# A change to a kernel

A Trainium2 kernel in Tile for eight cores. Each change is traced through the code before it is run; then its result is given, and at the end why.

## The inputs

From the reference program:

~~~python
D_MODEL = 1024
BATCH = 1
SEQ = 1024
DEPTH = 1
N_MIXERS = 2
MLSTM_HEADS = 4
MLSTM_DQK = D_MODEL // (2 * MLSTM_HEADS)
MLSTM_DV = D_MODEL // MLSTM_HEADS
MLSTM_QK = MLSTM_HEADS * MLSTM_DQK
MLSTM_V = MLSTM_HEADS * MLSTM_DV
MLSTM_IN = 2 * MLSTM_QK + 2 * MLSTM_V + 2 * MLSTM_HEADS
CHUNK = 64
SCONV_WIDTH = D_MODEL
CONV_K = 3
D_FF = 2816
EPS = 1e-6
kernel_name = "xlstm_shortconv_convffn_hybrid"
_drawn_inputs = setup_float32
def setup_float32(seed: int = 0) -> dict:
    key = jax.random.key(0)
    ks = jax.random.split(key, 24)
    f32 = jnp.float32
    def nrm(k, shape, scale):
        return jax.random.normal(k, shape, f32) * scale
    def gain(k, shape):
        return 1.0 + 0.02 * jax.random.normal(k, shape, f32)
    b_i = 0.1 * jax.random.normal(ks[3], (MLSTM_HEADS,), f32)
    b_f = 3.0 + 0.5 * jax.random.normal(ks[4], (MLSTM_HEADS,), f32)
    return {
        "x": jax.random.normal(ks[0], (BATCH, SEQ, D_MODEL), f32),
        "l0_norm_mix": gain(ks[1], (D_MODEL,)),
        "l0_mlstm_w_in": nrm(ks[2], (D_MODEL, MLSTM_IN), D_MODEL ** -0.5),
        "l0_mlstm_b_gates": jnp.concatenate([b_i, b_f]),
        "l0_mlstm_head_norm": gain(ks[5], (MLSTM_HEADS, MLSTM_DV)),
        "l0_mlstm_w_out": nrm(ks[6], (MLSTM_V, D_MODEL), MLSTM_V ** -0.5),
        "l0_norm_ffn": gain(ks[7], (D_MODEL,)),
        "l0_ffn_w_up": nrm(ks[8], (D_MODEL, 2 * D_FF), D_MODEL ** -0.5),
        "l0_ffn_conv_w": nrm(ks[9], (CONV_K, 2 * D_FF), CONV_K ** -0.5),
        "l0_ffn_conv_b": nrm(ks[10], (2 * D_FF,), 0.02),
        "l0_ffn_w_down": nrm(ks[11], (D_FF, D_MODEL), D_FF ** -0.5),
        "l1_norm_mix": gain(ks[12], (D_MODEL,)),
        "l1_sconv_w_in": nrm(ks[13], (D_MODEL, 3 * SCONV_WIDTH), D_MODEL ** -0.5),
        "l1_sconv_conv_w": nrm(ks[14], (CONV_K, SCONV_WIDTH), CONV_K ** -0.5),
        "l1_sconv_conv_b": nrm(ks[15], (SCONV_WIDTH,), 0.02),
        "l1_sconv_w_out": nrm(ks[16], (SCONV_WIDTH, D_MODEL), SCONV_WIDTH ** -0.5),
        "l1_norm_ffn": gain(ks[17], (D_MODEL,)),
        "l1_ffn_w_up": nrm(ks[18], (D_MODEL, 2 * D_FF), D_MODEL ** -0.5),
        "l1_ffn_conv_w": nrm(ks[19], (CONV_K, 2 * D_FF), CONV_K ** -0.5),
        "l1_ffn_conv_b": nrm(ks[20], (2 * D_FF,), 0.02),
        "l1_ffn_w_down": nrm(ks[21], (D_FF, D_MODEL), D_FF ** -0.5),
        "final_norm": gain(ks[22], (D_MODEL,)),
    }
def setup_float32(seed=0):
    import zlib
    import numpy as np
    out = dict(_drawn_inputs(seed))
    spreads = {}
    factors = {'l0_mlstm_head_norm': 5.104,
     'l0_norm_ffn': 4.199,
     'l0_ffn_conv_b': 4.31,
     'final_norm': 2.818}
    for name, (base, spread) in spreads.items():
        noise = np.random.default_rng([zlib.crc32(name.encode()), seed]).standard_normal(out[name].shape)
        drawn = base * np.exp(spread * noise) if base else spread * noise
        out[name] = __import__('jax').numpy.asarray(drawn.astype(out[name].dtype))
    for name, factor in factors.items():
        out[name] = (out[name] * factor).astype(out[name].dtype)
    return out
def setup_inputs():
    return {k: jnp.asarray(v).astype(jnp.bfloat16) for k, v in setup_float32(0).items()}
~~~

## The kernel

This version passes the check below.

~~~python
from concourse import mybir, bass
from concourse.libnrt import PhysicalAddress, get_dma_mask_from_physical, logical_to_physical_core_id
from concourse.masks import make_identity
BF = mybir.dt.bfloat16
F32 = mybir.dt.float32
ALU = mybir.AluOpType
ACT = mybir.ActivationFunctionType
EPS = 1e-6
FF = 2816
Q = FF // 4
def input_shard_spec():
    quarter = ("core_b", "hbm")
    return {"x": (None, "core_a", None), "l0_mlstm_head_norm": (quarter, None)}
def _arms(tc):
    for arm in tc.SwitchCoreId([mybir.EngineType.Pool], n=512):
        lg = arm.logical
        base = lg - lg % 8
        phys = [logical_to_physical_core_id(base + r, arm.node_id_4, trn_type="TRN2") for r in range(8)]
        yield lg % 8, phys
def _send(tc, cc, sem, plan):
    for r, phys in _arms(tc):
        todo = plan(r)
        taken = 0
        transfers = []
        for dst_rank, n_eng, pieces in todo:
            legal = get_dma_mask_from_physical(phys[r], phys[dst_rank]) & ~taken
            engines = [e for e in range(16) if legal >> e & 1][:n_eng]
            assert len(engines) == n_eng
            mask = sum(1 << e for e in engines)
            taken |= mask
            pa = PhysicalAddress.from_phys(phys[dst_rank])
            transfers.append(bass.RemoteDMATransfer(
                dma_engine_mask=mask,
                pieces=[([src], [bass.Dst(dst, rid=pa.rid, pnc=pa.pnc, write_sem=sem.sem)]) for src, dst in pieces],
            ))
        if transfers:
            cc.remote_dma_fused(transfers)
def kernel(tc, ins, outs):
    nc = tc.nc
    out = outs[0]
    x = ins["x"]
    w_in = ins["l0_mlstm_w_in"]
    w_up = ins["l0_ffn_w_up"]
    w_down = ins["l0_ffn_w_down"]
    V, S, G, T, Y = nc.vector, nc.scalar, nc.gpsimd, nc.tensor, nc.sync
    with (
        tc.sbuf_pool(name="const", bufs=1) as cp,
        tc.sbuf_pool(name="work", bufs=2) as wk,
        tc.psum_pool(name="ps", bufs=8) as pp,
    ):
        def ps(name="ps"):
            return pp.tile([128, 512], F32, name=name, tag="ps")
        xr = cp.tile([128, 4, 1024], BF, name="xr", tag="A1")
        nhalf = cp.tile([128, 4], F32, name="nhalf")
        V.memset(nhalf[:], -0.5)
        rq = cp.tile([128, 8], F32, name="rq")
        grw = cp.tile([8, 128], BF, name="grw")
        S.dma_start(out=grw[:], in_=ins["l0_norm_mix"].rearrange("(k p) -> k p", p=128))
        S.activation(rq[0:1, 0:1], nhalf[0:1, 0:1], ACT.Softplus)
        for a in range(4):
            Y.dma_start(out=xr[:, a, :], in_=x[0, a * 128:(a + 1) * 128, :])
        wv = w_in.rearrange("(k p) c -> p k c", p=128)
        wg = cp.tile([128, 8, 8], BF, name="wg")
        Y.dma_start(out=wg[:], in_=wv[:, :, 3072:3080])
        hq = nc.sync.partition_id() % 4
        pidv = nc.vector.partition_id()
        hv = pidv % 4
        def rsqrt(dst, src, n):
            V.tensor_scalar(out=dst, in0=src, scalar1=EPS, scalar2=None, op0=ALU.add)
            G.tensor_tensor(out=dst, in0=dst, in1=nhalf[0:n, 0:dst.shape[1]], op=ALU.pow)
        stR = cp.tile([128, 260], BF, name="stR")
        hsR = [cp.tile([128, 4, 2, 64], BF, name=f"hsR{j}") for j in range(2)]
        x2R = [cp.tile([128, 4, 8, 64], BF, name=f"x2R{j}") for j in range(2)]
        haR = cp.tile([128, 16], BF, name="haR")
        acR = [cp.tile([128, 22, 64 + 2 * j], BF, name=f"acR{j}") for j in range(2)]
        gaR = [cp.tile([128, 4, 1024], BF, name=f"gaR{j}") for j in range(2)]
        gaX = cp.tile([2, 1024], BF, name="gaX")
        shared = [gaX[:], stR[:], haR[:]] + [t[:] for t in hsR + x2R + acR + gaR]
        idb = cp.tile([128, 128], BF, name="idb")
        make_identity(nc, idb[:])
        idf = cp.tile([128, 128], F32, name="idf")
        make_identity(nc, idf[:])
        onesf = cp.tile([128, 128], F32, name="onesf")
        V.memset(onesf[:], 1.0)
        onesn = cp.tile([128, 128], BF, name="onesn")
        V.memset(onesn[:], 1.0 / 1024.0)
        zrow = cp.tile([128, 512], BF, name="zrow")
        V.memset(zrow[:], 0.0)
        triu = cp.tile([128, 128], F32, name="triu")
        G.affine_select(out=triu[:], in_=onesf[:], pattern=[[1, 128]], compare_op=ALU.is_ge, fill=0.0, base=0, channel_multiplier=-1)
        nflag = cp.tile([128, 8], F32, name="nflag")
        V.memset(nflag[:, 0:4], 0.0)
        V.memset(nflag[:, 4:8], 1.0)
        flag = cp.tile([128, 1], F32, name="flag")
        V.tensor_copy(flag[:], nflag[:, bass.ds(pidv, 1)])
        wkv = cp.tile([128, 8, 384], BF, name="wkv", tag="A3")
        for lo in (0, 4):
            k = slice(lo, lo + 4)
            Y.dma_start(out=wkv[:, k, 0:128], in_=wv[:, k, bass.ds(hq * 128 + 512, 128)])
            Y.dma_start(out=wkv[:, k, 128:384], in_=wv[:, k, bass.ds(hq * 256 + 1024, 256)])
        bgb = cp.tile([128, 8], BF, name="bgb")
        Y.dma_start(out=bgb[:], in_=ins["l0_mlstm_b_gates"][:].partition_broadcast(128))
        wq = cp.tile([128, 8, 128], BF, name="wq", tag="A6")
        Y.dma_start(out=wq[:], in_=wv[:, :, bass.ds(hq * 128, 128)])
        wo = cp.tile([128, 8, 256], BF, name="wo", tag="A5")
        for lo in (0, 4):
            k = slice(lo, lo + 4)
            Y.dma_start(out=wo[:, k, :], in_=wv[:, k, bass.ds(hq * 256 + 2048, 256)])
        hnb = cp.tile([128, 256], BF, name="hnb")
        Y.dma_start(out=hnb[:], in_=ins["l0_mlstm_head_norm"][0].partition_broadcast(128))
        xo = cp.tile([64, 2, 1024], BF, name="xo")
        for j in range(2):
            Y.dma_start(out=xo[:, j, :], in_=x[0, bass.ds(hq * 64 + j * 256, 64), :])
        wout = cp.tile([128, 8, 1024], BF, name="wout", tag="A7")
        for k in range(8):
            Y.dma_start(out=wout[:, k, :], in_=ins["l0_mlstm_w_out"][k * 128:(k + 1) * 128, :])
        grf = cp.tile([16, 128], BF, name="grf")
        Y.dma_start(out=grf[0:8, :], in_=ins["l0_norm_ffn"].rearrange("(k p) -> k p", p=128))
        Y.dma_start(out=grf[8:16, :], in_=ins["final_norm"].rearrange("(k p) -> k p", p=128))
        wup = cp.tile([128, 8, 2 * Q], BF, name="wup")
        uv = w_up.rearrange("(k p) c -> p k c", p=128)
        def load_up(lo, gate):
            V.tensor_copy(wup[0:1, lo:lo + 4, 0:769:768], gate.rearrange("p (k c) -> p k c", k=4))
            for k in range(lo, lo + 4):
                Y.dma_start(out=wup[:, k, 0:Q], in_=uv[:, k, bass.ds(hq * Q, Q)])
                Y.dma_start(out=wup[:, k, Q + 64:2 * Q], in_=uv[:, k, bass.ds(hq * Q + FF, 640)])
            if lo == 0:
                Y.dma_start(out=wup[:, :, Q:Q + 64], in_=uv[:, :, bass.ds(hq * Q + (FF + 640), 64)])
        cw = cp.tile([44, 128], BF, name="cw")
        cwd = ins["l0_ffn_conv_w"].rearrange("t (g c) -> t g c", g=2)
        cbd = ins["l0_ffn_conv_b"].rearrange("(g c) -> g c", g=2)
        for g in range(2):
            for t in range(4):
                src = cwd[t, g] if t < 3 else cbd[g]
                Y.dma_start(out=cw[t * 10 + g * 5:t * 10 + g * 5 + 5, :], in_=src[bass.ds(hq * Q, 640)].rearrange("(i c) -> i c", c=128))
            Y.dma_start(out=cw[40:43, g * 64:g * 64 + 64], in_=cwd[:, g, bass.ds(hq * Q + 640, 64)])
            Y.dma_start(out=cw[43:44, g * 64:g * 64 + 64], in_=cbd[g:g + 1, bass.ds(hq * Q + 640, 64)])
        wdn = cp.tile([128, 22, 1024], BF, name="wdn")
        def load_down(hs, gate):
            V.tensor_copy(wdn[0:1, hs[0] * 5:hs[-1] * 5 + 5, 0:1], gate[:, 0:5 * len(hs)].unsqueeze(2))
            for h in hs:
                for i in range(5):
                    Y.dma_start(out=wdn[:, h * 5 + i, :], in_=w_down[h * Q + i * 128:h * Q + i * 128 + 128, :])
                p0 = (h % 2) * 64
                Y.dma_start(out=wdn[p0:p0 + 64, 20 + h // 2, :], in_=w_down[h * Q + 640:h * Q + 704, :])
        with tc.collective(replica_groups=[list(range(8))], shared_outs=shared, sems=16) as cc, tc.manual_schedule():
            sems = list(cc.sems)
            def warm(n):
                wp = ps("wp")
                for _ in range(n):
                    T.matmul(wp[:], lhsT=zrow[:, 0:128], rhs=zrow[:], start=True, stop=True)
            warm(5)
            gps = pp.tile([128, 8], BF, name="gps", tag="ps")
            T.transpose(gps[:], grw[:], idb[0:8, 0:8])
            gcol = cp.tile([128, 24], F32, name="gcol")
            V.tensor_copy(gcol[:, 0:8], gps[:])
            hn5 = cp.tile([128, 256], BF, name="hn5")
            onec = cp.tile([128, 1], BF, name="onec")
            V.memset(onec[:], 1.0)
            st = cp.tile([128, 260], BF, name="st")
            V.memset(st[:, 257:258], 0.0)
            lf = cp.tile([128, 5], F32, name="lf")
            V.memset(lf[:, 4:5], 0.0)
            lfp = cp.tile([128, 5], F32, name="lfp")
            V.memset(lfp[:, 0:1], 0.0)
            ssq = cp.tile([128, 4], F32, name="ssq")
            xg = cp.tile([128, 8, 512], BF, name="xg", tag="A2")
            gz = pp.tile([128, 4, 8], F32, name="gz", tag="ps")
            def blk(a):
                return slice(a * 128, a * 128 + 128)
            def gate_proj(a):
                for k in range(8):
                    T.matmul(gz[:, a, :], lhsT=xg[:, k, blk(a)], rhs=wg[:, k, :], start=(k == 0), stop=(k == 7))
            vau = cp.tile([128, 4, 256], BF, name="vau")
            kr = cp.tile([128, 4, 128], BF, name="kr")
            pks = {}
            def kv(a, ks):
                if a not in pks:
                    pks[a] = ps("pk")
                for k in ks:
                    T.matmul(pks[a][:, 0:384], lhsT=xg[:, k, blk(a)], rhs=wkv[:, k, :], start=(k == 0), stop=(k == 7))
            def kr_ev(a):
                V.tensor_scalar(out=kr[:, a, :], in0=pks[a][:, 0:128], scalar1=r[:, a:a + 1], scalar2=None, op0=ALU.mult)
            def v_ev(a):
                S.activation(vau[:, a, :], pks[a][:, 128:384], ACT.Copy, scale=r[:, a:a + 1])
            for a in range(4):
                junk = wk.tile([128, 1024], BF, name="junk", tag="junk", bufs=1)
                S.activation(junk[:], xr[:, a, :], ACT.Square, scale=1.0 / 32.0, accum_out=ssq[:, a:a + 1])
                pt = pp.tile([128, 8, 128], BF, name="pt", tag="ps")
                pt3 = pt
                if a == 3:
                    pt3 = pp.tile([128, 8, 128], BF, name="pt", tag="ps")
                for k in range(8):
                    T.transpose((pt if k < 5 else pt3)[:, k, :], xr[:, a, k * 128:(k + 1) * 128], idb[:])
                nv = 8 if a < 3 else 5
                if a == 2:
                    r = cp.tile([128, 4], F32, name="r")
                    rsqrt(r[:, 0:3], ssq[:, 0:3], 128)
                if a == 3:
                    rsqrt(r[:, 3:4], ssq[:, 3:4], 128)
                V.tensor_tensor(out=xg[:, 0:nv, blk(a)], in0=pt[:, 0:nv], in1=gcol[:, 0:nv].unsqueeze(2).to_broadcast([128, nv, 128]), op=ALU.mult)
                for k in range(nv, 8):
                    S.activation(xg[:, k, blk(a)], pt3[:, k, :], ACT.Copy, scale=gcol[:, k:k + 1])
                if a > 1:
                    gate_proj(a - 2)
                    if a == 2:
                        warm(2)
            for g in gaR + [gaX]:
                G.memset(g[:], 0.0)
            kv(0, range(0, 4))
            gate_proj(2)
            kv(1, range(0, 4))
            gate_proj(3)
            kv(0, range(4, 8))
            full = range(8)
            bgf = cp.tile([128, 8], F32, name="bgf")
            V.tensor_copy(bgf[:], bgb[:])
            zb = cp.tile([128, 4, 8], F32, name="zb")
            V.tensor_tensor(out=zb[:], in0=gz[:], in1=r[:].unsqueeze(2).to_broadcast([128, 4, 8]), op=ALU.mult)
            z2 = cp.tile([128, 4, 2], F32, name="z2")
            V.tensor_tensor(
                out=z2[:].unsqueeze(3), in0=zb[:].rearrange("p a (g h) -> p a g h", g=2)[:, :, :, bass.ds(hv, 1)],
                in1=bgf[:].rearrange("p (g h) -> p g h", g=2)[:, :, bass.ds(hv, 1)].unsqueeze(1).to_broadcast([128, 4, 2, 1]), op=ALU.add)
            li = z2[:, :, 0:1]
            S.activation(lf[:, 0:4].unsqueeze(2), z2[:, :, 1:2], ACT.Softplus, scale=-1.0)
            S.activation(rq[0:1, 0:1], nhalf[0:1, 0:1], ACT.Exp)
            V.tensor_tensor_scan(out=lfp[:, 1:5], data0=zrow[:, 0:4], data1=lf[:, 0:4], initial=0.0, op0=ALU.add, op1=ALU.add)
            kv(1, range(4, 6))
            bps = ps("bps")
            T.matmul(bps[:, 0:5], lhsT=triu[:], rhs=lf[:], start=True, stop=False)
            T.matmul(bps[:, 0:5], lhsT=onesf[:], rhs=lfp[:], start=False, stop=True)
            kv(1, range(6, 8))
            nb = cp.tile([128, 5], F32, name="nb")
            V.tensor_copy(nb[:], bps[:, 0:5])
            gs = cp.tile([128, 4], F32, name="gs")
            V.tensor_tensor(out=gs[:].unsqueeze(2), in0=li, in1=nb[:, 0:4].unsqueeze(2), op=ALU.add)
            gbc = ps("gbc")
            for c in range(4):
                T.matmul(gbc[:, blk(c)], lhsT=gs[:, c:c + 1].to_broadcast([128, 128]), rhs=idf[:], start=True, stop=True)
            kv(2, full)
            kr_ev(0)
            v_ev(0)
            kr_ev(1)
            v_ev(1)
            mbc = cp.tile([128, 512], F32, name="mbc", tag="A4")
            V.tensor_tensor_scan(out=mbc[:], data0=zrow[:], data1=gbc[:], initial=-3.0e38, op0=ALU.add, op1=ALU.max)
            mx = cp.tile([128, 2], F32, name="mx")
            V.tensor_scalar(out=mx[:, 0:1], in0=mbc[:, 511:512], scalar1=0.0, scalar2=None, op0=ALU.max)
            V.tensor_scalar(out=mx[:, 1:2], in0=mx[:, 0:1], scalar1=-1.0, scalar2=None, op0=ALU.mult)
            v_ev(2)
            ws = cp.tile([128, 4], F32, name="ws")
            S.activation(ws[:], gs[:], ACT.Exp, bias=mx[:, 1:2])
            rws = cp.tile([128, 4], F32, name="rws")
            V.tensor_tensor(out=st[:, 258:260].bitcast(F32), in0=mx[:, 0:1], in1=nb[:, 4:5], op=ALU.subtract)
            V.tensor_tensor(out=rws[:], in0=r[:], in1=ws[:], op=ALU.mult)
            kw = cp.tile([128, 4, 128], BF, name="kw")
            def weigh(c):
                V.tensor_scalar(out=kw[:, c, :], in0=pks[c][:, 0:128], scalar1=rws[:, c:c + 1], scalar2=None, op0=ALU.mult)
            dms = {}
            def decay1(c):
                lo = max(256, c * 128)
                n = 512 - lo
                dm = cp.tile([128, n], BF, name=f"dm1{c}")
                S.activation(dm[:], mbc[:, lo:lo + n], ACT.Exp, bias=gs[:, c:c + 1], scale=-1.0)
                if c >= 2:
                    G.affine_select(out=dm[:, 0:128], in_=dm[:, 0:128], pattern=[[1, 128]], compare_op=ALU.is_ge, fill=0.0, base=0, channel_multiplier=-1)
                dms[1, c] = (dm, lo, n)
            def decay(j):
                t0 = j * 256
                for c in range(2 * j + 2):
                    lo = max(t0, c * 128)
                    n = t0 + 256 - lo
                    dm = cp.tile([128, n], BF, name=f"dm{j}{c}")
                    S.activation(dm[:], mbc[:, lo:lo + n], ACT.Exp, bias=gs[:, c:c + 1], scale=-1.0)
                    if c >= 2 * j:
                        G.affine_select(out=dm[:, 0:128], in_=dm[:, 0:128], pattern=[[1, 128]], compare_op=ALU.is_ge, fill=0.0, base=0, channel_multiplier=-1)
                    dms[j, c] = (dm, lo, n)
            kv(3, full)
            weigh(0)
            weigh(1)
            weigh(2)
            v_ev(3)
            weigh(3)
            kr_ev(2)
            kr_ev(3)
            qT = cp.tile([128, 512], BF, name="qT")
            pqs = {}
            def queries(v, ks=full):
                if v not in pqs:
                    pqs[v] = ps("pq")
                pq = pqs[v]
                h2 = slice(v * 256, v * 256 + 256)
                for k in ks:
                    T.matmul(pq[:, 0:256], lhsT=wq[:, k, :], rhs=xg[:, k, h2], start=(k == 0), stop=(k == 7))
            def q_ev(v, eng):
                eng(qT[:, v * 256:v * 256 + 256], pqs[v][:, 0:256])
            queries(0, range(0, 4))
            stp = ps("stp")
            for c in range(4):
                T.matmul(stp[:, 0:256], lhsT=kw[:, c, :], rhs=vau[:, c, :], start=(c == 0), stop=(c == 3))
            for c in range(4):
                T.matmul(stp[:, 256:257], lhsT=kw[:, c, :], rhs=onec[:], start=(c == 0), stop=(c == 3))
            queries(0, range(4, 8))
            S.copy(st[:, 0:257], stp[:, 0:257])
            _send(tc, cc, sems[0], lambda q: [((q + 4) % 8, 8, [(st[:], stR[:])])])
            kT = cp.tile([128, 512], BF, name="kT")
            pkt = pp.tile([128, 512], BF, name="pkt", tag="ps")
            for a in range(4):
                T.transpose(pkt[:, blk(a)], kr[:, a, :], idb[:])
            mcp = ps("mcp")
            mcol = cp.tile([128, 4], F32, name="mcol")
            for a in range(2):
                T.matmul(mcp[:, a:a + 1], lhsT=mbc[0:1, blk(a)], rhs=onesf[0:1, 0:1], start=True, stop=True)
            q_ev(0, V.tensor_copy)
            S.copy(kT[:], pkt[:])
            decay(0)
            load_up(0, st[0:1, 0:8])
            hsT = [cp.tile([128, 4, 2, 64], BF, name=f"hsT{j}") for j in range(2)]
            og = cp.tile([128, 4, 256], BF, name="og")
            pT = {}
            nqs = {}
            scs = []
            for j in range(2):
                scs.append(cp.tile([128, 16], F32, name=f"sc{j}"))
            sps = {}
            def scores(j):
                for c in range(2 * j + 2):
                    dm, lo, n = dms[j, c]
                    if c % 2 == 0:
                        sp2 = ps("sp")
                    sps[j, c] = sp2[:, (c % 2) * 256:(c % 2) * 256 + n]
                    T.matmul(sps[j, c], lhsT=kT[:, blk(c)], rhs=qT[:, lo:lo + n], start=True, stop=True)
            def scores_ev(j, c):
                dm, lo, n = dms[j, c]
                p = cp.tile([128, n], BF, name=f"pT{j}{c}")
                V.tensor_tensor(out=p[:], in0=sps[j, c], in1=dm[:], op=ALU.mult)
                pT[j, c] = (p, lo)
            ths = {}
            def ogate(a):
                po = ps("po")
                for k in range(8):
                    T.matmul(po[:, 0:256], lhsT=xg[:, k, blk(a)], rhs=wo[:, k, :], start=(k == 0), stop=(k == 7))
                def ev():
                    th = wk.tile([128, 256], BF, name="th", tag="th", bufs=4)
                    S.activation(th[:], po[:, 0:256], ACT.Tanh, scale=rq[:, 4 + a:5 + a])
                    ths[a] = th
                return ev
            def ogate_ev(a):
                V.scalar_tensor_tensor(out=og[:, a, :], in0=ths[a][:], scalar=1.0, in1=hn5[:], op0=ALU.add, op1=ALU.mult)
            dns = {}
            def nq_new(a):
                if a % 2 == 0:
                    dns[a // 2] = pp.tile([128, 4], F32, name="dn", tag="ps")
                nqs[a] = ps("nq")
            def intra(a):
                j, u = a // 2, a % 2
                if a not in nqs:
                    nq_new(a)
                for c in range(a + 1):
                    p, lo = pT[j, c]
                    T.matmul(nqs[a][:, 0:256], lhsT=p[:, a * 128 - lo:a * 128 - lo + 128], rhs=vau[:, c, :], start=(c == 0), stop=(c == a))
                for c in range(a + 1):
                    p, lo = pT[j, c]
                    T.matmul(dns[j][:, u:u + 1], lhsT=p[:, a * 128 - lo:a * 128 - lo + 128], rhs=onec[:], start=(c == 0), stop=(c == a))
            def inter(a):
                j, u = a // 2, a % 2
                if a not in nqs:
                    nq_new(a)
                T.matmul(nqs[a][:, 256:512], lhsT=qT[:, blk(a)], rhs=cin[:, 0:256], start=True, stop=True)
                T.matmul(dns[j][:, 2 + u:3 + u], lhsT=qT[:, blk(a)], rhs=cin[:, 256:257], start=True, stop=True)
            hh = {}
            tms = {}
            def mix_tm(a):
                tms[a] = wk.tile([128, 256], F32, name="tm", tag="tm")
                S.activation(tms[a][:], nqs[a][:, 256:512], ACT.Copy, scale=ab[:, 4 + a:5 + a])
            def mix_h(a):
                sc = scs[a // 2]
                u = a % 2
                hh[a] = wk.tile([128, 256], F32, name="hs", tag="hs", bufs=4)
                V.scalar_tensor_tensor(out=hh[a][:], in0=nqs[a][:, 0:256], scalar=ab[:, a:a + 1], in1=tms[a][:], op0=ALU.mult, op1=ALU.add)
                jk = wk.tile([128, 256], BF, name="jk", tag="jk")
                S.activation(jk[:], hh[a][:], ACT.Square, scale=1.0 / 16.0, accum_out=sc[:, 10 + u:11 + u])
            def mix_dn(j):
                sc = scs[j]
                al, be = ab[:, 2 * j:2 * j + 2], ab[:, 4 + 2 * j:6 + 2 * j]
                V.tensor_tensor(out=sc[:, 0:2], in0=dns[j][:, 0:2], in1=al, op=ALU.mult)
                V.tensor_tensor(out=sc[:, 2:4], in0=dns[j][:, 2:4], in1=be, op=ALU.mult)
                V.tensor_tensor(out=sc[:, 0:2], in0=sc[:, 0:2], in1=sc[:, 2:4], op=ALU.add)
            def mix_den(j):
                sc = scs[j]
                G.tensor_scalar(out=sc[:, 2:4], in0=sc[:, 0:2], scalar1=EPS, scalar2=None, op0=ALU.mult)
                G.tensor_tensor(out=sc[:, 4:6], in0=sc[:, 0:2], in1=sc[:, 2:4], op=ALU.mult)
            def mix_pow(j, u):
                sc = scs[j]
                a = 2 * j + u
                V.tensor_scalar(out=sc[:, 8 + u:9 + u], in0=sc[:, 4 + u:5 + u], scalar1=em2[:, a:a + 1], scalar2=sc[:, 10 + u:11 + u], op0=ALU.max, op1=ALU.add)
                G.tensor_tensor(out=sc[:, 14 + u:15 + u], in0=sc[:, 8 + u:9 + u], in1=nhalf[:, 0:1], op=ALU.pow)
            tps = {}
            hgs = {}
            def gated(j, u):
                sc = scs[j]
                hg = wk.tile([128, 256], BF, name="hg", tag="hg")
                V.scalar_tensor_tensor(out=hg[:], in0=hh[2 * j + u][:], scalar=sc[:, 14 + u:15 + u], in1=og[:, 2 * j + u, :], op0=ALU.mult, op1=ALU.mult)
                hgs[j, u] = hg
            def heads(j):
                for u in range(2):
                    tp = pp.tile([128, 2, 128], BF, name="tp", tag="ps")
                    for v in range(2):
                        T.transpose(tp[:, v, :], hgs[j, u][:, v * 128:(v + 1) * 128], idb[:])
                    src = tp[:].rearrange("p v (q t) -> p q v t", q=2)
                    if u == 0:
                        S.copy(hsT[j][:, 0:2], src)
                    else:
                        V.tensor_copy(hsT[j][:, 2:4], src)
                _send(tc, cc, sems[1 + j], lambda q, j=j: [
                    ((q // 4) * 4 + (q + i) % 4, 4, [(hsT[j][:, (q + i) % 4], hsR[j][:, q % 4])]) for i in range(4)])
            x2t = cp.tile([128, 1040], F32, name="x2t", tag="A3")
            x2 = [x2t[:, 0:512].rearrange("p (d t) -> p d t", d=8), x2t[:, 512:1040].rearrange("p (d t) -> p d t", d=8)]
            x2nt = cp.tile([128, 2, 8, 64], BF, name="x2nt", tag="A4")
            x2n = [x2nt[:, j] for j in range(2)]
            sqs, xgs, rps, r2s = {}, {}, {}, {}
            xbs = {}
            def out_proj(j, half):
                if half == 0:
                    cc.wait_inc(sems[1 + j], 16, acquire=[hsR[j][:]])
                    sqs[j] = wk.tile([128, 8, 64], BF, name="sq", tag="sq")
                    xgs[j] = wk.tile([128, 8, 64], F32, name="xgf", tag="xgf", bufs=1)
                d0, w = (0, 5) if half == 0 else (5, 3)
                xb = pp.tile([128, w, 64], F32, name="xb", tag="ps")
                xbs[j, half] = xb
                for d in range(w):
                    for k in range(8):
                        T.matmul(xb[:, d, :], lhsT=wout[:, k, (d0 + d) * 128:(d0 + d + 1) * 128], rhs=hsR[j][:, k // 2, k % 2, :], start=(k == 0), stop=(k == 7))
            def out_ev(j, half):
                d0, w = (0, 5) if half == 0 else (5, 3)
                dd = slice(d0, d0 + w)
                xb = xbs[j, half]
                V.tensor_tensor(out=x2[j][:, dd, 0:64], in0=xb[:], in1=xT[:, j, dd], op=ALU.add)
                S.activation(sqs[j][:, dd], x2[j][:, dd, 0:64], ACT.Square)
                G.tensor_tensor(out=xgs[j][:, dd], in0=x2[j][:, dd, 0:64], in1=gcol[:, 8 + d0:8 + d0 + w].unsqueeze(2).to_broadcast([128, w, 64]), op=ALU.mult)
            r2s = {}
            def ffn_norm1(j):
                rps[j] = ps("rp")
                for d in range(8):
                    T.matmul(rps[j][0:64, 0:1], lhsT=sqs[j][:, d, :], rhs=onesn[:, 0:1], start=(d == 0), stop=(d == 7))
                r2s[j] = wk.tile([64, 1], F32, name="r2", tag="r2")
                rsqrt(r2s[j][:], rps[j][0:64, 0:1], 64)
            def ffn_norm2(j):
                T.matmul(rps[j][:, 64:128], lhsT=r2s[j][:].to_broadcast([64, 128]), rhs=idf[0:64, 0:64], start=True, stop=True)
                V.tensor_tensor(out=x2n[j], in0=xgs[j][:], in1=rps[j][:, 64:128].unsqueeze(1).to_broadcast([128, 8, 64]), op=ALU.mult)
                if j == 1:
                    V.tensor_copy(hal[:], x2n[1][:, :, 62:64])
                    hal2 = hal[:].rearrange("p k t -> p (k t)")
                    _send(tc, cc, sems[5], lambda q: [
                        (4 - (q // 4) * 4 + i, 2, [(hal2, haR[:])]) for i in range(4)] if q % 4 == 3 else [])
                _send(tc, cc, sems[3 + j], lambda q: [
                    ((q // 4) * 4 + (q + i) % 4, 4, [(x2n[j], x2R[j][:, q % 4])]) for i in range(4)])
            xT = cp.tile([128, 2, 8, 64], BF, name="xT")
            def own_rows(j):
                xp = pp.tile([128, 8, 64], BF, name="xp", tag="ps")
                for k in range(8):
                    T.transpose(xp[:, k, :], xo[:, j, k * 128:(k + 1) * 128], idb[0:64, 0:64])
                return lambda: S.copy(xT[:, j], xp[:])
            scores(0)
            for a in range(2, 4):
                T.matmul(mcp[:, a:a + 1], lhsT=mbc[0:1, blk(a)], rhs=onesf[0:1, 0:1], start=True, stop=True)
            V.tensor_scalar(out=rq[:, 0:4], in0=r[:], scalar1=float(128 ** -0.5), scalar2=None, op0=ALU.mult)
            V.tensor_scalar(out=rq[:, 4:8], in0=r[:], scalar1=0.5, scalar2=None, op0=ALU.mult)
            V.tensor_scalar(out=hn5[:], in0=hnb[:], scalar1=0.5, scalar2=None, op0=ALU.mult)
            po0 = ogate(0)
            for c in range(4):
                decay1(c)
            scores_ev(0, 0)
            scores_ev(0, 1)
            V.tensor_copy(mcol[:], mcp[:, 0:4])
            intra(0)
            intra(1)
            cc.wait_inc(sems[0], 8, acquire=[stR[:]])
            cin = cp.tile([128, 257], BF, name="cin")
            m_in = cp.tile([128, 1], F32, name="m_in")
            mt = cp.tile([128, 4], F32, name="mt")
            ea = cp.tile([128, 12], F32, name="ea")
            V.tensor_tensor(out=m_in[:], in0=stR[:, 258:260].bitcast(F32), in1=flag[:], op=ALU.mult)
            V.tensor_scalar(out=mt[:], in0=mcol[:], scalar1=m_in[:], scalar2=None, op0=ALU.max)
            V.tensor_tensor(out=ea[:, 0:4], in0=mcol[:], in1=mt[:], op=ALU.subtract)
            V.tensor_scalar(out=ea[:, 4:8], in0=mt[:], scalar1=-1.0, scalar2=m_in[:], op0=ALU.mult, op1=ALU.add)
            V.scalar_tensor_tensor(out=ea[:, 8:12], in0=mt[:], scalar=-1.0, in1=nb[:, 0:4], op0=ALU.mult, op1=ALU.add)
            V.tensor_scalar(out=cin[:], in0=stR[:, 0:257], scalar1=flag[:], scalar2=None, op0=ALU.mult)
            S.activation(ea[:], ea[:], ACT.Exp)
            ab = cp.tile([128, 8], F32, name="ab")
            V.tensor_tensor(out=ab[:].rearrange("p (u c) -> p u c", u=2), in0=ea[:, 0:8].rearrange("p (u c) -> p u c", u=2), in1=rq[:, 0:4].unsqueeze(1).to_broadcast([128, 2, 4]), op=ALU.mult)
            em2 = cp.tile([128, 4], F32, name="em2")
            inter(0)
            inter(1)
            po0()
            mix_tm(0)
            mix_tm(1)
            po1 = ogate(1)
            queries(1)
            V.scalar_tensor_tensor(out=em2[:], in0=ea[:, 8:12], scalar=EPS, in1=ea[:, 8:12], op0=ALU.mult, op1=ALU.mult)
            mix_dn(0)
            mix_h(0)
            mix_h(1)
            mix_den(0)
            po1()
            q_ev(1, S.copy)
            mix_pow(0, 0)
            mix_pow(0, 1)
            ogate_ev(0)
            ogate_ev(1)
            inter(2)
            inter(3)
            scores(1)
            mix_tm(2)
            mix_tm(3)
            gated(0, 0)
            gated(0, 1)
            scores_ev(1, 0)
            heads(0)
            S.activation(rq[0:1, 0:1], nhalf[0:1, 0:1], ACT.Silu)
            load_up(4, hsT[0][0:1, 0, 0, 0:8])
            scores_ev(1, 1)
            scores_ev(1, 2)
            scores_ev(1, 3)
            intra(2)
            intra(3)
            xe0 = own_rows(0)
            xe0()
            mix_h(2)
            mix_h(3)
            mix_dn(1)
            mix_den(1)
            gps2 = pp.tile([128, 16], BF, name="gps2", tag="ps")
            T.transpose(gps2[:], grf[:], idb[0:16, 0:16])
            V.tensor_copy(gcol[:, 8:24], gps2[:])
            hal = cp.tile([128, 8, 2], BF, name="hal")
            out_proj(0, 0)
            out_ev(0, 0)
            out_proj(0, 1)
            out_ev(0, 1)
            ffn_norm1(0)
            mix_pow(1, 0)
            mix_pow(1, 1)
            po2 = ogate(2)
            po2()
            ffn_norm2(0)
            po3 = ogate(3)
            po3()
            xe1 = own_rows(1)
            ogate_ev(2)
            gated(1, 0)
            ogate_ev(3)
            gated(1, 1)
            xe1()
            heads(1)
            load_down([0, 1], hsT[1][0:1, 2, 0, 0:10])
            warm(4)
            cpp = pp.tile([128, 44], BF, name="cpp", tag="ps")
            T.transpose(cpp[:], cw[:], idb[0:44, 0:44])
            cwf = cp.tile([128, 4, 11], F32, name="cwf")
            V.tensor_copy(cwf[:, :, 0:10], cpp[:, 0:40].rearrange("p (t i) -> p t i", t=4))
            V.tensor_copy(cwf[:, :, 10:11], cpp[:, 40:44].unsqueeze(2))
            def wtile(k, i):
                c = i * 128 if i < 5 else 640 if i == 10 else 768 + (i - 5) * 128
                return wup[:, k, c:c + 128]
            pS = cp.tile([128, 11, 514], BF, name="pS", tag="A1")
            actb = cp.tile([128, 3120], BF, name="actb", tag="A2")
            act0 = actb[:, 0:1536].rearrange("p (q i t) -> p q i t", q=4, i=6)
            act1 = actb[:, 1536:3120].rearrange("p (q i t) -> p q i t", q=4, i=6)
            act = [act0, act1]
            G.memset(act1[:, 1:4, :, 64:66], 0.0)
            x2K = cp.tile([128, 8, 258], BF, name="x2K", tag="A7")
            us = {}
            def up(j, i):
                pu = ps("pu")
                n = 256 + 2 * j
                for k in range(8):
                    T.matmul(pu[:, 0:n], lhsT=wtile(k, i), rhs=x2K[:, k, :] if j else x2R[0][:, :, k, :], start=(k == 0), stop=(k == 7))
                S.copy(pS[:, i, j * 256:j * 256 + n], pu[:, 0:n])
                u = wk.tile([128, 256], BF, name="u", tag="u", bufs=12)
                S.activation(u[:], pu[:, 0:256], ACT.Identity, scale=cwf[:, 2, i:i + 1], bias=cwf[:, 3, i:i + 1])
                us[j, i] = u
            def glu(j, i):
                if i < 5:
                    gg, vv, lo = us[j, i][:], us[j, 5 + i][:], 0
                else:
                    gg, vv, lo = us[j, 10][0:64, :], us[j, 10][64:128, :], 64
                sg = wk.tile([128, 256], BF, name="sg", tag="sg", bufs=3)
                S.activation(sg[lo:128, :], gg, ACT.Silu)
                E = V if j == 1 and i == 4 else G
                E.tensor_tensor(out=act[j][lo:128, :, i, 0:64], in0=sg[lo:128, :].rearrange("p (q t) -> p q t", q=4), in1=vv.rearrange("p (q t) -> p q t", q=4), op=ALU.mult)
            def conv(j, i):
                u = us[j, i]
                lo = 2 - 2 * j
                o = j * 256 + lo - 2
                n = 256 - lo
                for t in (1, 0):
                    V.scalar_tensor_tensor(out=u[:, lo:256], in0=pS[:, i, o + t:o + t + n], scalar=cwf[:, t, i:i + 1], in1=u[:, lo:256], op0=ALU.mult, op1=ALU.add)
            hc = cp.tile([128, 11, 4], F32, name="hc")
            hd = cp.tile([128, 11, 2], F32, name="hd")
            hu = cp.tile([128, 11, 2], F32, name="hu")
            hs2 = cp.tile([128, 6, 2], F32, name="hsg")
            def tap(t):
                return cwf[:, t, :].unsqueeze(2).to_broadcast([128, 11, 2])
            def head_first():
                G.tensor_copy(hc[:, :, 2:4], pS[:, :, 0:2])
                G.tensor_tensor(out=hd[:], in0=hc[:, :, 2:4], in1=tap(2), op=ALU.mult)
                G.tensor_tensor(out=hd[:], in0=hd[:], in1=tap(3), op=ALU.add)
            def head_last():
                G.tensor_copy(hc[:, :, 0:2], pS[:, :, 512:514])
                for t in range(2):
                    G.tensor_tensor(out=hu[:], in0=hc[:, :, t:t + 2], in1=tap(t), op=ALU.mult)
                    G.tensor_tensor(out=hd[:], in0=hd[:], in1=hu[:], op=ALU.add)
                S.activation(hs2[:, 0:5, :], hd[:, 0:5, :], ACT.Silu)
                S.activation(hs2[64:128, 5, :], hd[0:64, 10, :], ACT.Silu)
                G.tensor_tensor(out=act1[:, 0, 0:5, 64:66], in0=hs2[:, 0:5, :], in1=hd[:, 5:10, :], op=ALU.mult)
                G.tensor_tensor(out=act1[64:128, 0, 5, 64:66], in0=hs2[64:128, 5, :], in1=hd[64:128, 10, :], op=ALU.mult)
            def exch(j):
                def plan(q):
                    h = q % 4
                    p0 = (h % 2) * 64
                    todo = []
                    for i in range(4):
                        d = (h + i) % 4
                        todo.append(((q // 4) * 4 + d, 4, [
                            (act[j][:, d, 0:5, :], acR[j][:, h * 5:h * 5 + 5, :]),
                            (act[j][64:128, d, 5, :], acR[j][p0:p0 + 64, 20 + h // 2, :]),
                        ]))
                    return todo
                _send(tc, cc, sems[6 + j], plan)
            cc.wait_inc(sems[3], 16, acquire=[x2R[0][:]])
            up(0, 0)
            up(0, 5)
            conv(0, 0)
            conv(0, 5)
            out_proj(1, 0)
            out_ev(1, 0)
            out_proj(1, 1)
            out_ev(1, 1)
            up(0, 1)
            ffn_norm1(1)
            up(0, 6)
            conv(0, 1)
            ffn_norm2(1)
            up(0, 2)
            up(0, 7)
            conv(0, 6)
            load_down([2, 3], hal[0:1, :, :].rearrange("p k t -> p (k t)"))
            glu(0, 0)
            tiles = [(0, [2, 7]), (0, [3, 8]), (0, [4, 9]), (0, [10]), (1, [10]), (1, [0, 5]), (1, [1, 6]), (1, [2, 7]), (1, [3, 8]), (1, [4, 9])]
            ready = (0, 1)
            for n, (j, ii) in enumerate(tiles):
                if n:
                    if n == 2:
                        cc.wait_inc(sems[5], 2, acquire=[haR[:]])
                        cc.wait_inc(sems[4], 16, acquire=[x2R[1][:]])
                        G.tensor_scalar(out=x2K[:, :, 256:258], in0=haR[:].rearrange("p (k t) -> p k t", t=2), scalar1=flag[:], scalar2=None, op0=ALU.mult)
                        for q in range(4):
                            (V if q else G).tensor_copy(x2K[:, :, q * 64:q * 64 + 64], x2R[1][:, q])
                    for i in ii:
                        up(j, i)
                if n == 9:
                    head_last()
                if ready:
                    glu(*ready)
                if n == 4:
                    head_first()
                if n == 5:
                    exch(0)
                for i in ii:
                    conv(j, i)
                ready = (j, min(ii[0], 5))
            G.tensor_copy(x2[1][:, :, 64:66], x2[0][:, :, 0:2])
            glu(*ready)
            exch(1)
            x3t = cp.tile([128, 1040], F32, name="x3t", tag="A5")
            x3 = [x3t[:, 0:512].rearrange("p (d t) -> p d t", d=8), x3t[:, 512:1040].rearrange("p (d t) -> p d t", d=8)]
            x3gt = cp.tile([128, 1040], BF, name="x3gt", tag="A6")
            x3g = [x3gt[:, 0:512].rearrange("p (d t) -> p d t", d=8), x3gt[:, 512:1040].rearrange("p (d t) -> p d t", d=8)]
            sq3 = [cp.tile([128, 8, 64 + 2 * j], BF, name=f"sq3{j}") for j in range(2)]
            def down(j, ds):
                yb = ps("yb")
                w = len(ds)
                m = 64 + 2 * j
                yv = yb[:, 0:w * m].rearrange("p (d t) -> p d t", d=w)
                for u, d in enumerate(ds):
                    for k in range(22):
                        T.matmul(yv[:, u, :], lhsT=wdn[:, k, d * 128:(d + 1) * 128], rhs=acR[j][:, k, :], start=(k == 0), stop=(k == 21))
                dd = slice(ds[0], ds[0] + w)
                V.tensor_tensor(out=x3[j][:, dd], in0=yv, in1=x2[j][:, dd], op=ALU.add)
                S.activation(sq3[j][:, dd], x3[j][:, dd], ACT.Square)
                V.tensor_tensor(out=x3g[j][:, dd], in0=x3[j][:, dd], in1=gcol[:, 16 + ds[0]:16 + ds[0] + w].unsqueeze(2).to_broadcast([128, w, m]), op=ALU.mult)
            def finish(j):
                m = 64 + 2 * j
                rp = ps("rp")
                for d in range(8):
                    T.matmul(rp[0:m, 0:1], lhsT=sq3[j][:, d, :], rhs=onesn[:, 0:1], start=(d == 0), stop=(d == 7))
                r3 = wk.tile([m, 1], F32, name="r3", tag="r3")
                rsqrt(r3[:], rp[0:m, 0:1], m)
                xts = [pp.tile([m, 512], BF, name="xt", tag="ps") for _ in range(2)]
                for d in range(8):
                    T.transpose(xts[d // 4][:, (d % 4) * 128:(d % 4) * 128 + 128], x3g[j][:, d, :], idb[:])
                fo = wk.tile([m, 1024], BF, name="fo", tag="fo", bufs=1)
                S.activation(fo[:, 0:512], xts[0][:], ACT.Copy, scale=r3[:])
                V.tensor_scalar(out=fo[:, 512:1024], in0=xts[1][:], scalar1=r3[:], scalar2=None, op0=ALU.mult)
                for q, phys in _arms(tc):
                    if q:
                        legal = get_dma_mask_from_physical(phys[q], phys[0])
                        engines = [e for e in range(16) if legal >> e & 1][:8]
                        mask = sum(1 << e for e in engines)
                        pa = PhysicalAddress.from_phys(phys[0])
                        p0 = (q // 4) * 64
                        pieces = [(fo[0:64], gaR[j][p0:p0 + 64, q % 4, :])]
                        if j == 1 and q == 4:
                            pieces.append((fo[64:66], gaX[:]))
                        cc.remote_dma_fused([bass.RemoteDMATransfer(dma_engine_mask=mask, pieces=[
                            ([src], [bass.Dst(dst, rid=pa.rid, pnc=pa.pnc, write_sem=sems[8 + 2 * j + q // 4].sem)]) for src, dst in pieces])])
                    else:
                        for half in range(2):
                            cc.wait_inc(sems[8 + 2 * j + half], 24 + 8 * half, acquire=[gaR[j][half * 64:half * 64 + 64]] + ([gaX[:]] if j and half else []))
                t0 = j * 256
                Y.dma_start(out=out[0, t0 + 2 - 2 * j:t0 + 64, :], in_=fo[2 - 2 * j:64])
                if j:
                    Y.dma_start(out=out[0, 0:2, :], in_=fo[64:66])
                Y.dma_start(out=out[0, t0 + 64:t0 + 256, :].rearrange("(q t) d -> t q d", q=3), in_=gaR[j][0:64, 1:4])
                t0 += 512
                if j:
                    for q in range(4):
                        (Y, S)[q % 2].dma_start(out=out[0, t0 + q * 64:t0 + q * 64 + 64, :], in_=gaR[j][64:128, q])
                    S.dma_start(out=out[0, 512:514, :], in_=gaX[:])
                else:
                    Y.dma_start(out=out[0, t0 + 2:t0 + 64, :], in_=gaR[j][66:128, 0])
                    Y.dma_start(out=out[0, t0 + 64:t0 + 256, :].rearrange("(q t) d -> t q d", q=3), in_=gaR[j][64:128, 1:4])
            cc.wait_inc(sems[6], 16, acquire=[acR[0][:]])
            down(0, [0, 1, 2, 3])
            down(0, [4, 5, 6, 7])
            cc.wait_inc(sems[7], 16, acquire=[acR[1][:]])
            down(1, [0])
            finish(0)
            down(1, [1, 2, 3])
            down(1, [4, 5, 6])
            down(1, [7])
            finish(1)
~~~

## The check

Each version is built for the chip and then run in the instruction-level simulator with its race detector on. The run must end, and the outputs must be finite and agree with the reference within bounds. A version can fail by a data race, a semaphore race, a deadlock, NaN or inf, wrong values, a read of memory that it has not written, or a refusal by the build. The simulator fills memory that was never written with NaN and refuses most reads of bytes that still belong to an earlier tile. Tile gives a tile its slot at its first write; tiles of one tag take their slots in the order in which the code first writes them, while other ready work may be reordered; a deadlock over slots is found when the kernel is built. The race detector takes semaphore waits and drains, with what follows from them, as order. Queue order serves between TensorE's matmuls and transposes, except in the row-tile case below; on another engine it does not order a compute instruction's write after an earlier compute instruction's read, whatever the distance. It also counts as data races, when nothing orders them, two engines on one PSUM bank and 32-partition quadrant, reads included; two matmuls from different row tiles of one tiling mode into one bank and quadrant; and two Pool instructions in which different Q7 cores both read or both write the same 16 partitions, the cores being counted from each operand's start partition. A wait on an engine's compute instruction covers its earlier compute instructions. Most reads of SBUF or PSUM bytes last written under another tensor's name are refused, padding included.

## Change 1, to the kernel above

~~~diff
--- before.py
+++ after.py
@@ -129,12 +129,15 @@
         cw = cp.tile([44, 128], BF, name="cw")
         cwd = ins["l0_ffn_conv_w"].rearrange("t (g c) -> t g c", g=2)
         cbd = ins["l0_ffn_conv_b"].rearrange("(g c) -> g c", g=2)
-        for g in range(2):
-            for t in range(4):
-                src = cwd[t, g] if t < 3 else cbd[g]
-                Y.dma_start(out=cw[t * 10 + g * 5:t * 10 + g * 5 + 5, :], in_=src[bass.ds(hq * Q, 640)].rearrange("(i c) -> i c", c=128))
-            Y.dma_start(out=cw[40:43, g * 64:g * 64 + 64], in_=cwd[:, g, bass.ds(hq * Q + 640, 64)])
-            Y.dma_start(out=cw[43:44, g * 64:g * 64 + 64], in_=cbd[g:g + 1, bass.ds(hq * Q + 640, 64)])
+        def load_conv():
+            for g in range(2):
+                Y.dma_start(
+                    out=cw[0:30, :].rearrange("(t r) c -> t r c", r=10)[:, g * 5:g * 5 + 5, :],
+                    in_=cwd[:, g, bass.ds(hq * Q, 640)].rearrange("t (i c) -> t i c", c=128))
+                Y.dma_start(out=cw[30 + g * 5:35 + g * 5, :], in_=cbd[g, bass.ds(hq * Q, 640)].rearrange("(i c) -> i c", c=128))
+            for g in range(2):
+                Y.dma_start(out=cw[40:43, g * 64:g * 64 + 64], in_=cwd[:, g, bass.ds(hq * Q + 640, 64)])
+                Y.dma_start(out=cw[43:44, g * 64:g * 64 + 64], in_=cbd[g:g + 1, bass.ds(hq * Q + 640, 64)])
         wdn = cp.tile([128, 22, 1024], BF, name="wdn")
         def load_down(hs, gate):
             V.tensor_copy(wdn[0:1, hs[0] * 5:hs[-1] * 5 + 5, 0:1], gate[:, 0:5 * len(hs)].unsqueeze(2))
@@ -315,6 +318,7 @@
             S.copy(kT[:], pkt[:])
             decay(0)
             load_up(0, st[0:1, 0:8])
+            load_conv()
             hsT = [cp.tile([128, 4, 2, 64], BF, name=f"hsT{j}") for j in range(2)]
             og = cp.tile([128, 4, 256], BF, name="og")
             pT = {}
@@ -336,9 +340,12 @@
                 V.tensor_tensor(out=p[:], in0=sps[j, c], in1=dm[:], op=ALU.mult)
                 pT[j, c] = (p, lo)
             ths = {}
-            def ogate(a):
-                po = ps("po")
-                for k in range(8):
+            pos = {}
+            def ogate(a, ks=full):
+                if a not in pos:
+                    pos[a] = ps("po")
+                po = pos[a]
+                for k in ks:
                     T.matmul(po[:, 0:256], lhsT=xg[:, k, blk(a)], rhs=wo[:, k, :], start=(k == 0), stop=(k == 7))
                 def ev():
                     th = wk.tile([128, 256], BF, name="th", tag="th", bufs=4)
@@ -402,8 +409,10 @@
                 hg = wk.tile([128, 256], BF, name="hg", tag="hg")
                 V.scalar_tensor_tensor(out=hg[:], in0=hh[2 * j + u][:], scalar=sc[:, 14 + u:15 + u], in1=og[:, 2 * j + u, :], op0=ALU.mult, op1=ALU.mult)
                 hgs[j, u] = hg
-            def heads(j):
+            def heads(j, nw=0):
                 for u in range(2):
+                    if u:
+                        warm(nw)
                     tp = pp.tile([128, 2, 128], BF, name="tp", tag="ps")
                     for v in range(2):
                         T.transpose(tp[:, v, :], hgs[j, u][:, v * 128:(v + 1) * 128], idb[:])
@@ -506,6 +515,9 @@
             q_ev(1, S.copy)
             mix_pow(0, 0)
             mix_pow(0, 1)
+            gps2 = pp.tile([128, 16], BF, name="gps2", tag="ps")
+            T.transpose(gps2[:], grf[:], idb[0:16, 0:16])
+            S.copy(gcol[:, 8:24], gps2[:])
             ogate_ev(0)
             ogate_ev(1)
             inter(2)
@@ -530,9 +542,6 @@
             mix_h(3)
             mix_dn(1)
             mix_den(1)
-            gps2 = pp.tile([128, 16], BF, name="gps2", tag="ps")
-            T.transpose(gps2[:], grf[:], idb[0:16, 0:16])
-            V.tensor_copy(gcol[:, 8:24], gps2[:])
             hal = cp.tile([128, 8, 2], BF, name="hal")
             out_proj(0, 0)
             out_ev(0, 0)
@@ -541,25 +550,27 @@
             ffn_norm1(0)
             mix_pow(1, 0)
             mix_pow(1, 1)
-            po2 = ogate(2)
+            ogate(2, range(0, 5))
+            ffn_norm2(0)
+            po2 = ogate(2, range(5, 8))
             po2()
-            ffn_norm2(0)
             po3 = ogate(3)
             po3()
             xe1 = own_rows(1)
+            warm(2)
             ogate_ev(2)
-            gated(1, 0)
-            ogate_ev(3)
-            gated(1, 1)
-            xe1()
-            heads(1)
-            load_down([0, 1], hsT[1][0:1, 2, 0, 0:10])
-            warm(4)
             cpp = pp.tile([128, 44], BF, name="cpp", tag="ps")
             T.transpose(cpp[:], cw[:], idb[0:44, 0:44])
             cwf = cp.tile([128, 4, 11], F32, name="cwf")
             V.tensor_copy(cwf[:, :, 0:10], cpp[:, 0:40].rearrange("p (t i) -> p t i", t=4))
             V.tensor_copy(cwf[:, :, 10:11], cpp[:, 40:44].unsqueeze(2))
+            gated(1, 0)
+            ogate_ev(3)
+            gated(1, 1)
+            xe1()
+            heads(1, 2)
+            load_down([0, 1], hsT[1][0:1, 2, 0, 0:10])
+            warm(2)
             def wtile(k, i):
                 c = i * 128 if i < 5 else 640 if i == 10 else 768 + (i - 5) * 128
                 return wup[:, k, c:c + 128]
@@ -725,9 +736,8 @@
                 Y.dma_start(out=out[0, t0 + 64:t0 + 256, :].rearrange("(q t) d -> t q d", q=3), in_=gaR[j][0:64, 1:4])
                 t0 += 512
                 if j:
-                    for q in range(4):
-                        (Y, S)[q % 2].dma_start(out=out[0, t0 + q * 64:t0 + q * 64 + 64, :], in_=gaR[j][64:128, q])
-                    S.dma_start(out=out[0, 512:514, :], in_=gaX[:])
+                    Y.dma_start(out=out[0, t0:t0 + 256, :].rearrange("(q t) d -> t q d", q=4), in_=gaR[j][64:128])
+                    Y.dma_start(out=out[0, 512:514, :], in_=gaX[:])
                 else:
                     Y.dma_start(out=out[0, t0 + 2:t0 + 64, :], in_=gaR[j][66:128, 0])
                     Y.dma_start(out=out[0, t0 + 64:t0 + 256, :].rearrange("(q t) d -> t q d", q=3), in_=gaR[j][64:128, 1:4])
~~~

### Trace

1. Hunks, in order.
 - `load_conv()` replaces the eager `cw` loads. Its DMA for taps 0 to 2 writes `cw[0:30, :].rearrange("(t r) c -> t r c", r=10)[:, g * 5:g * 5 + 5, :]`; the others write rows 30..39 and 40..43.
 - `load_conv()` is called after `load_up(0, ...)`, on the sync queue.
 - `ogate` takes `ks` and keeps its PSUM tile in `pos`.
 - `heads` takes `nw` and calls `warm(nw)` before its second transpose pair.
 - `gps2` and `gcol[:, 8:24]` move up, and the evacuation goes from `V.tensor_copy` to `S.copy`.
 - `ogate(2)` is split 5 + 3 around `ffn_norm2(0)`; `warm(2)` is added; `cpp`/`cwf` move before `gated(1, 0)`; `heads(1, 2)` and `warm(2)` replace `heads(1)` and `warm(4)`.
 - In `finish(1)` four DMAs become one from `gaR[1][64:128]`, and `gaX` leaves on the sync queue.

2. Is every row of `cw` written before `T.transpose(cpp[:], cw[:], ...)`? Read as partition t*10 + r:
 - g=0 gives rows 0..4, 10..14, 20..24.
 - g=1 gives 5..9, 15..19, 25..29.
 - The bias DMAs write 30..34 and 35..39.
 - Rows 40..42 and 43 get columns 0..63 and 64..127.

 The old target `t * 10 + g * 5` agrees for every t. Both sides of the merged DMA are [3, 5, 128]; the source walks tap t, then 128-element pieces of the 640 columns at `hq * Q`. By this reading the rows and values are unchanged.

3. May the destination step partitions in its second dimension? Its dims are [10 rows, 3], [1 row, 5], [1, 128]. The Trainium skill (DMA page) warns that such an SBUF-side pattern builds and runs, but that the chip takes the partition only from dim 0 and applies later steps inside that partition. On the chip, r=1 would then start 256 bytes beyond the start of its 256-byte row, in a neighbouring allocation, and rows 1..4 would stay unwritten. The stated exemption concerns a destination walked through a shape register; the printed lines put a register only in the source offset. So this is a real hardware hazard. The skill says the compiler rejects only the plain transposed form, and this is not that form. It also says the access pattern's own flat indexing reads a whole-row step as a move to another partition. Under that indexing all 30 rows land as in step 2. Which reading the simulator applies is not printed, so this place stays open.

4. Can the later `cw` load hang or race? `load_up(0)` is gated by a copy from `st`, written by `S.copy(st[:, 0:257], ...)`, and the `cw` DMAs follow on the same sync queue. The chain needs only `stp`, not a remote send. The next gate, in `load_up(4, hsT[0]...)`, is issued later. `cpp` therefore depends on nothing issued after it. Tile orders the transpose after the DMAs by their shared tile.

5. `gps2` moved: who writes `grf`? Both DMAs are issued before the collective, rows 0..7 and 8..15. ScalarE may read bf16 PSUM, and `gcol` is FP32 in SBUF. The first readers of columns 8 and up are in `out_ev(0, 0)`, after the copy. Earlier reads used columns 0..7. The next hazard is slots.

6. PSUM slots, eight under tag `ps`. The first writes before `gps2` are mcp, sp, po0, dn0, nq0, nq1, po1, pq1. Their last readers are all already in the code: `mcol`, `scores_ev(0, 1)`, `po0()`, `mix_dn(0)`, `mix_h(0)`, `mix_h(1)`, `po1()`, `q_ev(1, S.copy)`. So `gps2` can take mcp's slot. Then come dn1, nq2, nq3, sp, sp, tp, tp, seven more, while `gps2` closes at its copy. The ninth, xp, reuses it; the two `xb` follow `mix_dn(1)` and `mix_h(2)`, which are issued first. No tile waits on a reader placed after its successor.

7. Later slots: rp0, po2, po3, xp1, wp, cpp, tp, wp, tp, wp. The first `tp` sits eight tiles after an `xb` read in `out_ev(0, 0)`; the second sits eight after rp0, read in `ffn_norm2(0)`. xp1 is read by `xe1()` before `heads(1, 2)`. These close. `heads(0)` calls `warm(0)`: the `wp` tile has no write, so it takes no slot.

8. Does the split accumulation in `ogate(2)` lose its sum? k=0 has `start=True` in the `po2` bank; k=5..7 continue into the same tile through `pos[2]`. Between them `ffn_norm2(0)` writes `rps[0]`, first written earlier and still live, so in another bank. Its clear covers its own 2 KiB bank alone. `po2()` reads after k=7. The default `full` is `range(8)`, assigned before the `def`.

9. VectorE order: `cwf` is now written before `gated(1, 0)`. Its users, `up`, `conv` and `tap`, come later, and nothing it needs comes from `gated`. The extra warm matmuls use `zrow` and a private tile, written by TensorE alone.

10. Final store: t0 = 768, so rows 768 + q*64 + t come from `gaR[1][64 + t, q]`; q=0 gives 768..831 and q=3 gives 960..1023, as before. Ranks 4..7 send to `p0 = 64`, slot `q % 4`, and the pool's `wait_inc` names `gaR[j][64:128]` and `gaX`. Dim 0 on the SBUF side is the 64 partitions. `gaX` goes to rows 512..513, which the j=0 store skips with `t0 + 2`.

11. Weighing. The PSUM, slot, queue and store changes close on their lines. The riskiest new access is the `(t r) c` destination, which breaks a stated hardware rule; under chip addressing the transpose would meet unwritten rows of `cw` first. Under flat addressing, with no stated build refusal for this form, step 2's row coverage closes it. The forecast leans narrowly to a pass, with a refusal or an unwritten read of `cw` as the main alternatives.

Verdict before the run: it passes the check (chance of passing: 55 in 100).

### Result

The version read memory that it had not written, or went out of bounds.

~~~text
concourse.bass_interp.WorkerFailure: Worker process crashed during simulation: 1 (exit code 1), 2 (exit code 1), 3 (exit code 1), 4 (exit code 1), 5 (exit code 1), 6 (exit code 1), 7 (exit code 1), 8 (exit code 1)
Worker 1 raised ValueError: cw_184: access pattern [[1280, 3], [1, 640]] at element offset 0, with 2-byte elements, spans bytes [0, 1280) of each partition, counted from the tensor's first byte there, but the tensor's bytes there are [0, 256). On trn2 a run past the end does not wrap into the next partition: it lands on whatever is allocated after the tensor in the same one. Keep the access inside the tensor, or allocate one tensor that covers the whole range
(The other workers' errors are in this exception's `raised`, and on stderr.)
~~~

## Trying a fix

Step 3 found it: a partition step outside dim 0. In `cw_184`, [1280, 3] is ten rows of 128 elements per tap, and [1, 640] is five rows fused into one run; 640 two-byte elements make 1280 bytes against the row's 256.

~~~diff
--- before.py
+++ after.py
@@ -132,7 +132,6 @@
         def load_conv():
             for g in range(2):
-                Y.dma_start(
-                    out=cw[0:30, :].rearrange("(t r) c -> t r c", r=10)[:, g * 5:g * 5 + 5, :],
-                    in_=cwd[:, g, bass.ds(hq * Q, 640)].rearrange("t (i c) -> t i c", c=128))
+                for t in range(3):
+                    Y.dma_start(out=cw[t * 10 + g * 5:t * 10 + g * 5 + 5, :], in_=cwd[t, g, bass.ds(hq * Q, 640)].rearrange("(i c) -> i c", c=128))
                 Y.dma_start(out=cw[30 + g * 5:35 + g * 5, :], in_=cbd[g, bass.ds(hq * Q, 640)].rearrange("(i c) -> i c", c=128))
             for g in range(2):
~~~

Each tap now writes five whole rows, with dim 0 stepping one row and 128 elements inside it. Six such DMAs cover rows 0..29; the bias and tail DMAs cover the rest. The late `load_conv()` call and the merged final store stay, the latter with partitions in dim 0. Four more DMAs on the sync queue add little risk. A fault in the moved `gps2`, `cpp` or warm-up slots could still have been hidden, but steps 5 to 10 hold on recount. Chance of passing: 88 in 100.

The patched version passed the check.

The pass confirms the cause: the patch cures the fault, with one DMA per tap into five consecutive rows. The patched version was not run on a chip. It gives up the merged tap load, and no other printed DMA has that slip. "steps 5 to 10 hold on recount" is not exact: step 6 lists `dn0` before `nq0`, but `intra(0)` writes `nq0` first; the slots still close. No run tested the moved hunks alone.

## Why change 1 failed

The deciding rule, in the Trainium skill (DMA page) and in the message, is that an SBUF-side DMA takes its partitions from dim 0 only; later steps stay inside the partition. A chip is harmed too (not run): neighbouring bytes are overwritten and rows such as 1..4 stay unwritten. Before the change each tap had its own DMA, with dim 0 stepping one row, which kept these lines safe.

The trace in hindsight. Step 3 found the line, cited the rule and left open which reading the simulator applies. The error is in step 11, which let "flat addressing" and step 2's row coverage support a pass. The skill page says the DMA does not follow the flat reading, and under the other one the transpose of `cw` would take in rows that were never written, which the simulator fills with NaN, and NaN fails the check. Either that or a refusal should have ranked above a pass; the simulator refused the DMA itself.

Step 10's "the pool's `wait_inc`" is loose: that call executes nothing by default, and the stores wait because `acquire` names their source buffers. Recounting steps 6 and 7 confirms their reuse of slots, but step 6 lists `dn0` before `nq0` and `dn1` before `nq2`: `intra` and `inter` write the `nq` tile first, which changes nothing in its conclusion. The patched version passed with those hunks unchanged, so no second fault showed.

To carry over. For a DMA that reads or writes SBUF, above all one merged from several, write out the SBUF side's [step, count] list and check that only dim 0 steps whole rows and that the later dims stay inside one partition's bytes of the tensor. Only a destination walked through a DGE shape register may step partitions in later dims.
